# A change to a kernel

A Trainium2 kernel in raw Bass for eight cores. Each change is traced through the code before it is run; then its result is given, and at the end why.

## The inputs

From the reference program:

~~~python
D_MODEL = 1024
BATCH = 8
SEQ = 4096
DEPTH = 1
HEAD_DIM = 64
DIL_GROUPS = ((128, 1), (512, 4), (2048, 16))
DIL_HEADS = 4
DIL_WIDTH = len(DIL_GROUPS) * DIL_HEADS * HEAD_DIM
DIL_OUT = DIL_HEADS * HEAD_DIM
SWA_Q_HEADS = 16
SWA_KV_HEADS = 2
SWA_REP = SWA_Q_HEADS // SWA_KV_HEADS
SWA_WINDOW = 128
SWA_Q_WIDTH = SWA_Q_HEADS * HEAD_DIM
SWA_KV_WIDTH = SWA_KV_HEADS * HEAD_DIM
N_ALIBI_HEADS = SWA_Q_HEADS + len(DIL_GROUPS) * DIL_HEADS
ATTN_BLOCK = 128
SPLIT_SIZES = (DIL_WIDTH, DIL_WIDTH, DIL_WIDTH, SWA_Q_WIDTH, SWA_KV_WIDTH, SWA_KV_WIDTH, D_MODEL, D_MODEL)
SPLIT_POINTS = tuple(sum(SPLIT_SIZES[:i + 1]) for i in range(len(SPLIT_SIZES) - 1))
IN_COLS = sum(SPLIT_SIZES)
N_EXPERTS = 32
TOP_K = 4
D_FF = 1024
SWIGLU_LIMIT = 7.0
SWIGLU_ALPHA = 1.702
MOE_BLOCK = 128
LN_EPS = 1e-5
DEEPNORM_ALPHA = (2 * DEPTH) ** 0.25
DEEPNORM_BETA = (8 * DEPTH) ** -0.25
NEG_INF = -1e30
def setup_inputs(seed: int = 0) -> dict:
    key = jax.random.key(seed)
    ks = jax.random.split(key, 20)
    f32 = jnp.float32
    beta = DEEPNORM_BETA
    col_scale = jnp.concatenate([
        jnp.ones((2 * DIL_WIDTH,), f32), jnp.full((DIL_WIDTH,), beta, f32),
        jnp.ones((SWA_Q_WIDTH + SWA_KV_WIDTH,), f32), jnp.full((SWA_KV_WIDTH,), beta, f32),
        jnp.ones((2 * D_MODEL,), f32)])
    nrm = lambda k, shape: jax.random.normal(k, shape, f32)
    return {
        "x": nrm(ks[0], (BATCH, SEQ, D_MODEL)),
        "w_in": nrm(ks[1], (DEPTH, D_MODEL, IN_COLS)) * (D_MODEL ** -0.5) * col_scale,
        "sinks": 0.5 * nrm(ks[2], (DEPTH, SWA_Q_HEADS)),
        "w_proj_a": nrm(ks[3], (DEPTH, DIL_OUT, D_MODEL)) * (DIL_OUT ** -0.5),
        "w_proj_b": nrm(ks[4], (DEPTH, SWA_Q_WIDTH, D_MODEL)) * (SWA_Q_WIDTH ** -0.5),
        "w_out": nrm(ks[5], (DEPTH, D_MODEL, D_MODEL)) * (D_MODEL ** -0.5) * beta,
        "ln1_g": 1.0 + 0.05 * nrm(ks[6], (DEPTH, D_MODEL)),
        "ln1_b": 0.02 * nrm(ks[7], (DEPTH, D_MODEL)),
        "router_w": nrm(ks[8], (DEPTH, D_MODEL, N_EXPERTS)) * (D_MODEL ** -0.5),
        "router_b": 0.01 * nrm(ks[9], (DEPTH, N_EXPERTS)),
        "w_gate": nrm(ks[10], (DEPTH, N_EXPERTS, D_MODEL, D_FF)) * (D_MODEL ** -0.5),
        "b_gate": 0.02 * nrm(ks[11], (DEPTH, N_EXPERTS, D_FF)),
        "w_up": nrm(ks[12], (DEPTH, N_EXPERTS, D_MODEL, D_FF)) * (D_MODEL ** -0.5),
        "b_up": 0.02 * nrm(ks[13], (DEPTH, N_EXPERTS, D_FF)),
        "w_down": nrm(ks[14], (DEPTH, N_EXPERTS, D_FF, D_MODEL)) * (D_FF ** -0.5) * beta,
        "b_down": 0.02 * nrm(ks[15], (DEPTH, N_EXPERTS, D_MODEL)),
        "ln2_g": 1.0 + 0.05 * nrm(ks[16], (DEPTH, D_MODEL)),
        "ln2_b": 0.02 * nrm(ks[17], (DEPTH, D_MODEL)),
    }
~~~

## The kernel

This version passes the check below. Parts that the changes do not touch are left out, as marked.

~~~python
import numpy as np
from contextlib import ExitStack
import concourse.bass as bass
import concourse.mybir as mybir
from concourse.bass_utils import run_bass_kernel_spmd
F32 = mybir.dt.float32
BF16 = mybir.dt.bfloat16
I32 = mybir.dt.int32
U32 = mybir.dt.uint32
AF = mybir.ActivationFunctionType
ALU = mybir.AluOpType
AX = mybir.AxisListType
S = 4096
D = 1024
NT = S // 128
NCORES = 8
ALPHA = 2.0 ** 0.25
LN_EPS = 1e-5
NEG = -1.0e30
NE = 32
CAP = 640
NB = CAP // 128
SG = CAP // 2
NSLOT = NE * CAP
# ... lines 25 to 29 left out
def host_consts():
# ... lines 31 to 34 left out
    for m, (maxd, scale) in enumerate(MASKS):
# ... lines 36 to 70 left out
class Own:
    def __init__(self, sem):
        self.sem, self.n = sem, 0
    def mark(self, inst):
        inst.then_inc(self.sem, 1)
        self.n += 1
def build():
    nc = bass.Bass("TRN2", target_bir_lowering=False)
    x = nc.dram_tensor("x", [S, D], F32, kind="ExternalInput").ap()
    w_in = nc.dram_tensor("w_in", [D, IN_COLS], F32, kind="ExternalInput").ap()
# ... lines 81 to 83 left out
    out = nc.dram_tensor("out", [S, D], F32, kind="ExternalOutput").ap()
# ... lines 85 to 87 left out
    wpa_d = nc.dram_tensor("w_proj_a", [256, D], F32, kind="ExternalInput").ap()
    wpb_d = nc.dram_tensor("w_proj_b", [D, D], F32, kind="ExternalInput").ap()
    wo_d = nc.dram_tensor("w_out", [D, D], F32, kind="ExternalInput").ap()
    lnp_d = nc.dram_tensor("lnp", [128, 4 * D], F32, kind="ExternalInput").ap()
    rw_d = nc.dram_tensor("router_w", [D, 32], F32, kind="ExternalInput").ap()
    rb_d = nc.dram_tensor("rb", [128, 32], F32, kind="ExternalInput").ap()
    cst_d = nc.dram_tensor("cst", [128, 320], F32, kind="ExternalInput").ap()
    wgate_d = nc.dram_tensor("w_gate", [32, D, D], F32, kind="ExternalInput").ap()
    wup_d = nc.dram_tensor("w_up", [32, D, D], F32, kind="ExternalInput").ap()
    wdown_d = nc.dram_tensor("w_down", [32, D, D], F32, kind="ExternalInput").ap()
    bgu_d = nc.dram_tensor("bgu", [128, 512], F32, kind="ExternalInput").ap()
    bdn_d = nc.dram_tensor("b_down", [32, D], F32, kind="ExternalInput").ap()
    y32_d = nc.dram_tensor("y32_scratch", [S, D], F32, kind="ExternalOutput").ap()
    xs_d = nc.dram_tensor("xs_scratch", [NSLOT, D], BF16, kind="ExternalOutput").ap()
    ys_d = nc.dram_tensor("ys_scratch", [NSLOT + 128, D], BF16, kind="ExternalOutput").ap()
    gs_d = nc.dram_tensor("gs_scratch", [NSLOT, 1], F32, kind="ExternalOutput").ap()
    gT_d = nc.dram_tensor("gT_scratch", [32, S], F32, kind="ExternalOutput").ap()
    es = ExitStack()
    with es:
        def sb(name, shape, dt, st=es):
            return st.enter_context(nc.sbuf_tensor("sb_" + name, shape, dt))
        def ps(name, shape, dt, st=es):
            return st.enter_context(nc.psum_tensor("ps_" + name, shape, dt))
        def sem(name):
            return es.enter_context(nc.semaphore(name))
# ... lines 113 to 119 left out
        idx_all = sb("idx_all", [128, NT * 4], I32)
        gate_all = sb("gate_all", [128, NT * 4], F32)
        cst = sb("cst", [128, 320], F32)
        utri, ones_f, iota_e, ebase = cst[:, 0:128], cst[:, 128:256], cst[:, 256:288], cst[:, 288:320]
        W0 = sb("W0", [128, 8192], BF16)
        OT0 = sb("OT0", [128, 5120], BF16)
        XM = sb("XM", [128, 36864], BF16)
        xm = XM[:].rearrange("p (c t) -> p c t", c=8)
        xT, mT = xm[:, :, 512:S + 512], xm[:, :, 0:S]
        v_own = Own(sem("v_own"))
# ... lines 130 to 132 left out
        with ExitStack() as p1:
            negd = sb("negd", [128, 4, 256], F32, p1)
            QT = [sb("QT%d" % i, [128, S + 128], BF16, p1) for i in range(2)]
            KT = [sb("KT0", [128, S], BF16, p1), OT0]
            V = [sb("V%d" % i, [128, NT, 2, 65], BF16, p1) for i in range(2)]
            wq = [sb("wq%d" % i, [128, 8, 128], BF16, p1) for i in range(2)]
            wk = [sb("wk%d" % i, [128, 8, 128], BF16, p1) for i in range(2)]
            wv = [sb("wv%d" % i, [128, 8, 128], BF16, p1) for i in range(2)]
            bias = [sb("bias%d" % i, [128, 2, 512], F32, p1) for i in range(2)]
            tmp = [sb("tmp%d" % i, [128, 2, 512], F32, p1) for i in range(2)]
            PT = [sb("PT%d" % i, [128, 2, 512], BF16, p1) for i in range(4)]
            ob = [sb("ob%d" % i, [128, 4, 2, 64], BF16, p1) for i in range(2)]
            raw = [sb("raw%d" % i, [128, 2, 2, 65], F32, p1) for i in range(3)]
            den = [sb("den%d" % i, [128, 2, 2], F32, p1) for i in range(2)]
            minus = sb("minus", [128, 4, 2], F32, p1)
            with ExitStack() as p0:
                xb = [sb("xb%d" % i, [128, 4, D], BF16, p0) for i in range(2)]
                pst = [ps("pst%d" % i, [128, 1024], BF16, p0) for i in range(4)]
            nd = [sb("nd%d" % i, [128, 4, 3, 2, 65], F32, p1) for i in range(2)]
            oc = [sb("oc%d" % i, [128, 4, 2, 64], BF16, p1) for i in range(2)]
            pS = [ps("pS%d" % i, [128, 2, 512], F32, p1) for i in range(2)]
            pj = [ps("pj%d" % i, [128, 512], F32, p1) for i in range(2)]
            pO = [ps("pO%d" % i, [128, 2, 2, 65], F32, p1) for i in range(2)]
# ... lines 156 to 171 left out
        def sp_1(e):
# ... lines 173 to 175 left out
            for u in range(NU):
# ... lines 177 to 189 left out
                elif g > 0:
                    i = nd - 1
                    r = DIL[g]
                    nbs = NT // r
# ... lines 194 to 202 left out
        def pool_1(e):
# ... lines 204 to 224 left out
            def bias_of(j):
# ... lines 226 to 228 left out
                for h in range(2):
                    for kb in range(2):
                        m = e.tensor_scalar(out=bias[j % 2][:, h, kb * 256:(kb + 1) * 256], in0=negd[:, g, :],
                                            scalar1=float(slopes_of(g, p)[h]), scalar2=None, op0=ALU.mult)
                m.then_inc(s1_bias, 1)
            def sums_in(i):
                pp, t = i // 8, i % 8
                if i == 0:
                    e.wait_ge(s0_tr, NT)
# ... lines 238 to 244 left out
            def combine(i):
# ... lines 246 to 248 left out
                p_own.mark(e.tensor_tensor(out=b[:, :, 0, :, :], in0=b[:, :, 0, :, :], in1=b[:, :, 1, :, :], op=ALU.add))
                e.wait_ge(p_own.sem, p_own.n)
                p_own.mark(e.tensor_tensor(out=b[:, :, 0, :, :], in0=b[:, :, 0, :, :], in1=b[:, :, 2, :, :], op=ALU.add))
# ... lines 252 to 254 left out
                p_own.mark(e.tensor_tensor(out=b[:, :, 0, :, 64], in0=b[:, :, 0, :, 64], in1=minus[:], op=ALU.pow))
                e.wait_ge(p_own.sem, p_own.n)
                p_own.mark(e.tensor_tensor(out=oc[i % 2][:], in0=b[:, :, 0, :, 0:64],
# ... lines 258 to 263 left out
            p_own.mark(e.memset(minus[:], -1.0))
# ... lines 265 to 297 left out
        def pe_1(e):
# ... lines 299 to 308 left out
            def group(n):
# ... lines 310 to 329 left out
                else:
                    r = 1 if j < 0 else DIL[JOBS[j][0]]
                    nbs = NT // r
# ... lines 333 to 352 left out
            def values(u):
                j, t = u // 16, u % 16
                g = JOBS[j][0]
                nbs = NT // DIL[g]
# ... lines 357 to 399 left out
        def place_of(n):
# ... lines 401 to 406 left out
            dst = QT[j % 2] if kind == "Q" else KT[d]
            if r == 1:
                return dst[:, tg * 512:(tg + 1) * 512], pj[n % 2][:]
            w = 512 // r
            return (dst[:, 0:S].rearrange("p (r m) -> p r m", r=r)[:, :, tg * w:(tg + 1) * w],
                    pj[n % 2][:].rearrange("p (m r) -> p r m", r=r))
        def act_1(e):
            def take(n):
                e.wait_ge(s1_pj, n + 1)
                dst, src = place_of(n)
                e.copy(out=dst, in_=src).then_inc(s1_pja, 1)
# ... lines 418 to 449 left out
        def dve_1(e):
            def take(n):
                e.wait_ge(s1_pj, n + 1)
                dst, src = place_of(n)
                e.tensor_copy(out=dst, in_=src).then_inc(s1_pjv, 1)
            def turned(tg):
                for k in (1, 3):
                    i = tg * 4 + k
                    e.wait_ge(s0_tr, i + 1)
                    e.tensor_copy(out=xT[:, :, i * 128:(i + 1) * 128], in_=pst[k][:].rearrange("p (c t) -> p c t", c=8)).then_inc(s0_ev, 1)
            def result(u):
                p, t = JOBS[u // 16][1], u % 16
                ns = outs(u)[1]
                i = (ns - 1) // 2
                b = u % 2
                e.wait_ge(s1_pv, u + 1)
                v_own.mark(e.tensor_tensor(out=den[b][:], in0=pO[b][:, :, :, 64],
                                           in1=esink[:, p, :].unsqueeze(1).to_broadcast([128, 2, 2]), op=ALU.add))
                e.wait_ge(v_own.sem, v_own.n)
                v_own.mark(e.reciprocal(out=den[b][:], in_=den[b][:]))
                e.wait_ge(v_own.sem, v_own.n)
                if i >= 2 and t % 2 == 0:
                    e.wait_ge(d_ob[i % 2], 16 * (i // 2))
                e.tensor_tensor(out=ob[i % 2][:, t % 2 * 2:t % 2 * 2 + 2, :, :], in0=pO[b][:, :, :, 0:64],
                                in1=den[b][:].unsqueeze(3).to_broadcast([128, 2, 2, 64]), op=ALU.mult).then_inc(s1_ov, 1)
            e.wait_ge(d_ident, 16)
            e.tensor_copy(out=identb[:], in_=ident[:]).then_inc(s1_set, 1)
            turned(0)
            for tg in range(8):
                if tg + 1 < 8:
                    turned(tg + 1)
                for n in range(3 * tg, 3 * tg + 3):
                    if not by_act(n):
                        take(n)
            e.wait_ge(s1_esink, 1)
            for u in range(NU + 2):
                if u < NU:
                    j = u // 16
                    w = width(JOBS[j][0])
                    if u % 16 == 0:
                        e.wait_ge(s1_bias, j + 1)
                    e.wait_ge(s1_sc, u + 1)
                    if u >= 2:
                        e.wait_ge(s1_exp, u - 1)
                    e.tensor_tensor(out=tmp[u % 2][:, :, 0:w], in0=pS[u % 2][:, :, 0:w], in1=bias[j % 2][:, :, 0:w],
                                    op=ALU.add).then_inc(s1_add, 1)
                    for n in groups_at(u):
                        if not by_act(n):
                            take(n)
                if u >= 2 and JOBS[(u - 2) // 16][0] == 0:
                    result(u - 2)
        NSL = 8 * NT // 4
        pW = ExitStack()
        W = [W0] + [sb("W%d" % i, [128, 8192], BF16, pW) for i in range(1, 5)]
        def quarter(q, kind):
            n = 3 * q + kind
            w, m = (0, n) if n < 3 else (1 + (n - 3) // 4, (n - 3) % 4)
            return W[w][:, m * 2048:(m + 1) * 2048].rearrange("p (c f) -> p c f", c=8)
        wga, wgb, wpb = [[quarter(q, kind) for q in range(4)] for kind in range(3)]
        wpa = W0[:, 6144:8192].rearrange("p (c f) -> p c f", c=2)
        wo = W[4][:].rearrange("p (c f) -> p c f", c=8)
        oT = [OT0[:].rearrange("p (c t) -> p c t", c=10), W[3][:, 2048:7168].rearrange("p (c t) -> p c t", c=10)]
        NYB = 3
        with ExitStack() as p2:
            rw = sb("rw", [128, 8, 32], F32, p2)
            rb = sb("rb", [128, 32], F32, p2)
            ln1 = sb("ln1", [128, 2, 1024], F32, p2)
            sa = sb("sa", [128, 512], F32, p2)
            sb_ = sb("sb", [128, 512], F32, p2)
            xz = [sb("xz%d" % i, [128, D], F32, p2) for i in range(4)]
            ybf = [W[3][:, 7168:8192]] + [sb("ybf%d" % i, [128, D], BF16, p2)[:] for i in range(1, NYB)]
            yT = sb("yT", [128, 8, 128], F32, p2)
            stats = sb("stats", [128, 12], F32, p2)
            mv = [sb("mv%d" % i, [128, 4], F32, p2) for i in range(2)]
            nhalf = sb("nhalf", [128, 1], F32, p2)
            lg = sb("lg", [128, 32], F32, p2)
            top8 = sb("top8", [128, 8], F32, p2)
            idx8 = sb("idx8", [128, 8], U32, p2)
            idxf = [sb("idxf%d" % i, [128, 4], F32, p2) for i in range(2)]
            mask = sb("mask", [128, 32], F32, p2)
            slotf = sb("slotf", [128, 32], F32, p2)
            ovf = sb("ovf", [128, 32], F32, p2)
            lim = sb("lim", [128, 32], F32, p2)
            CNT = sb("CNT", [128, 32], F32, p2)
            oh = sb("oh", [128, 4, 4, 32], F32, p2)
            j4 = sb("j4", [128, 4, 32], F32, p2)
            gd = sb("gd", [128, 4, 32], F32, p2)
            gts = oh[0:32, :, :, :].rearrange("p t k x -> p (t k x)")
            slotk = sb("slotk", [128, 4, 4], F32, p2)
            okk = sb("okk", [128, 4, 4], F32, p2)
            e16 = sb("e16", [128, 4, 4], F32, p2)
            s4 = sb("s4", [128, 4], F32, p2)
            GA, GB, PA, PB, Z0, Z1, TB, CL = [ps("B%d" % i, [128, 512], F32, p2) for i in range(8)]
        d_c2, d_wpa, d_wo2 = sem("d_c2"), sem("d_wpa"), sem("d_wo2")
        d_w2 = [sem("d_w2_%d" % i) for i in range(4)]
        d_oT = [sem("d_oT%d" % i) for i in range(2)]
        d_x2 = [sem("d_x2_%d" % i) for i in range(4)]
        d_y32 = [sem("d_y32_%d" % i) for i in range(4)]
        d_xs2 = [sem("d_xs2_%d" % i) for i in range(NYB)]
        d_gs2, d_gts = sem("d_gs2"), sem("d_gts")
        s2_ga, s2_gb, s2_pa, s2_pb, s2_o, s2_rt, s2_lg, s2_ps, s2_gt = (sem("s2_" + n) for n in (
            "ga", "gb", "pa", "pb", "o", "rt", "lg", "ps", "gt"))
        s2_sa, s2_sb, s2_yTe, s2_yb, s2_e, s2_gts = (sem("s2_" + n) for n in ("sa", "sb", "yTe", "yb", "e", "gts"))
        s2_ma, s2_mb, s2_z, s2_var, s2_y, s2_mask, s2_dif, s2_clr, s2_idx, s2_gate, s2_gd = (sem("s2_" + n) for n in (
# ... lines 554 to 559 left out
        def tile_at(s, first):
            t = s - first
            return t // 2 if t >= 0 and t % 2 == 0 and t // 2 < NT else None
# ... lines 563 to 574 left out
        def pool_2w(e):
            for q in range(1, 4):
                quarter_in(e, q)
            for hf in range(2):
                hs = slice(hf * 512, (hf + 1) * 512)
# ... lines 580 to 589 left out
        def sp_2(e):
# ... lines 591 to 597 left out
            for s in range(NSLOTS):
# ... lines 599 to 602 left out
                if T is not None:
                    e.wait_ge(s2_y, T + 1)
                    e.dma_start(out=y32_d[T * 128:(T + 1) * 128, :], in_=xz[T % 4][:]).then_inc(d_y32[T % 4], 16)
                T = tile_at(s, 5)
                if T is not None:
                    x_in2(T)
                k = group_at(s, GT_AT)
                if k is not None:
                    e.wait_ge(s2_gts, k + 1)
                    e.dma_start(out=gT_d[:, k * 512:(k + 1) * 512], in_=gts).then_inc(d_gts, 16)
# ... lines 613 to 615 left out
        def pe_2(e):
# ... lines 617 to 640 left out
            def output(t):
                T, hf = t // 2, t % 2
# ... lines 643 to 648 left out
                for dc in range(8):
                    m = e.matmul(out=(Z0, Z1)[hf][:], lhsT=mT[:, dc, T * 128:(T + 1) * 128], rhs=wo[:, dc, hf * 512:(hf + 1) * 512],
                                 start=(dc == 0), stop=(dc == 7))
                m.then_inc(s2_o, 1)
            def router_tr(t):
                T, hf = t // 2, t % 2
                if hf == 0:
# ... lines 656 to 659 left out
                if k is not None:
                    e.wait_ge(s2_gts, k + 1)
                for c4 in range(4):
                    c = hf * 4 + c4
# ... lines 664 to 676 left out
            def gates_tr(k):
                e.wait_ge(s2_gd, k + 1)
                e.wait_ge(s2_yTe, min(8 * k + GT_AT - Y_AT, 2 * NT))
# ... lines 680 to 682 left out
            for s in range(NSLOTS):
# ... lines 684 to 686 left out
                if k is not None:
# ... lines 688 to 690 left out
                if 0 <= s - 8 < 2 * NT:
                    output(s - 8)
                T = tile_at(s, LOGITS_AT)
                if T is not None:
                    logits(T)
                if 0 <= s - Y_AT < 2 * NT:
                    router_tr(s - Y_AT)
                T = tile_at(s, POS_AT)
                if T is not None:
                    pos(T)
        def act_2(e):
            for s in range(NSLOTS):
                k = group_at(s, GT_AT)
                if k is not None:
# ... lines 705 to 708 left out
                if s < NSL:
                    for bank, done, dst, mine in ((GA, s2_ga, sa, s2_sa), (GB, s2_gb, sb_, s2_sb)):
# ... lines 711 to 713 left out
                        e.activation(out=dst[:], in_=bank[:], func=AF.Sigmoid).then_inc(mine, 1)
                t = s - Y_AT
                if 0 <= t < 2 * NT:
                    T, hf = t // 2, t % 2
                    e.wait_ge(s2_rt, t + 1)
                    if T >= 1 and hf == 0:
                        e.wait_ge(s2_lg, T)
                    e.copy(out=yT[:, hf * 4:(hf + 1) * 4, :], in_=TB[:].rearrange("p (c t) -> p c t", c=4)).then_inc(s2_yTe, 1)
                T = tile_at(s, CAST_AT)
                if T is not None:
# ... lines 724 to 727 left out
                if k is not None:
                    e.wait_ge(s2_dif, k + 1)
                    e.activation(out=e16[:], in_=e16[:], func=AF.Exp).then_inc(s2_e, 1)
        def dve_2(e):
            def own(inst):
                v_own.mark(inst)
                e.wait_ge(v_own.sem, v_own.n)
# ... lines 735 to 738 left out
            def choose(T):
                e.wait_ge(s2_lg, T + 1)
                own(e.tensor_tensor(out=lg[:], in0=CL[:, 0:32], in1=rb[:], op=ALU.add))
                own(e.max(out=top8[:], in_=lg[:]))
                e.tensor_scalar(out=mask[:], in0=lg[:], scalar1=top8[:, 3:4], scalar2=None, op0=ALU.is_ge).then_inc(s2_mask, 1)
                own(e.max_index(out=idx8[:], in_max=top8[:], in_values=lg[:]))
                own(e.tensor_copy(out=idxf[T % 2][:], in_=idx8[:, 0:4]))
                d = e.tensor_scalar(out=e16[:, T % 4, :], in0=top8[:, 0:4], scalar1=top8[:, 0:1], scalar2=None, op0=ALU.subtract)
                if T % 4 == 3:
                    d.then_inc(s2_dif, 1)
            def positions(T):
                e.wait_ge(s2_ps, T + 1)
                e.tensor_tensor(out=slotf[:], in0=CL[:, 32:64], in1=CNT[:], op=ALU.add)
                own(e.tensor_tensor(out=CNT[:], in0=CL[:, 64:96], in1=CNT[:], op=ALU.add))
                e.tensor_tensor(out=ovf[:], in0=slotf[:], in1=lim[:], op=ALU.is_ge).then_inc(s2_clr, 1)
            def place(T):
# ... lines 755 to 757 left out
                own(e.scalar_tensor_tensor(out=slotf[:], in0=ovf[:], scalar=1.0e6, in1=slotf[:], op0=ALU.mult, op1=ALU.add))
                own(e.tensor_tensor(out=oh[:, T % 4, :, :], in0=iota_e.unsqueeze(1).to_broadcast([128, 4, 32]),
                                    in1=idxf[T % 2][:].unsqueeze(2).to_broadcast([128, 4, 32]), op=ALU.is_equal))
                own(e.tensor_tensor(out=j4[:], in0=oh[:, T % 4, :, :], in1=slotf[:].unsqueeze(1).to_broadcast([128, 4, 32]), op=ALU.mult))
                own(e.reduce_sum(out=slotk[:, T % 4, :], in_=j4[:], axis=AX.X))
                e.tensor_scalar(out=idx_all[:, T * 4:(T + 1) * 4], in0=slotk[:, T % 4, :], scalar1=float(NSLOT), scalar2=None,
                                op0=ALU.min).then_inc(s2_idx, 1)
            def gates(k):
                ga = gate_all[:, k * 16:(k + 1) * 16].rearrange("p (t k) -> p t k", t=4)
                e.wait_ge(s2_e, k + 1)
                own(e.reduce_sum(out=s4[:], in_=e16[:], axis=AX.X))
                own(e.reciprocal(out=s4[:], in_=s4[:]))
                own(e.tensor_tensor(out=e16[:], in0=e16[:], in1=s4[:].unsqueeze(2).to_broadcast([128, 4, 4]), op=ALU.mult))
                own(e.tensor_scalar(out=okk[:], in0=slotk[:], scalar1=float(NSLOT), scalar2=None, op0=ALU.is_lt))
                e.tensor_tensor(out=ga, in0=e16[:], in1=okk[:], op=ALU.mult).then_inc(s2_gate, 1)
                e.wait_ge(s2_gate, k + 1)
                own(e.tensor_tensor(out=oh[:], in0=oh[:], in1=ga.unsqueeze(3).to_broadcast([128, 4, 4, 32]), op=ALU.mult))
# ... lines 775 to 777 left out
            def residual(t):
                T, hf = t // 2, t % 2
                hs = slice(hf * 512, (hf + 1) * 512)
                if hf == 0:
                    e.wait_ge(d_x2[T % 4], 16 * (T // 4 + 1))
                e.wait_ge(s2_o, t + 1)
                e.scalar_tensor_tensor(out=xz[T % 4][:, hs], in0=xz[T % 4][:, hs], scalar=float(ALPHA), in1=(Z0, Z1)[hf][:],
                                       op0=ALU.mult, op1=ALU.add).then_inc(s2_z, 1)
            def norm(T):
# ... lines 787 to 789 left out
                own(e.bn_stats(out=stats[:, 6:12], in_=z[:, 512:1024]))
                own(e.bn_aggr(out=m[:, 0:2], in_=stats[:, 0:12]))
                e.tensor_scalar(out=m[:, 2:3], in0=m[:, 1:2], scalar1=LN_EPS, scalar2=None, op0=ALU.add).then_inc(s2_var, 1)
                own(e.scalar_tensor_tensor(out=z[:], in0=z[:], scalar=m[:, 0:1], in1=ln1[:, 0, :],
                                           op0=ALU.subtract, op1=ALU.mult))
            for s in range(NSLOTS):
                if s == 8:
                    e.wait_ge(d_c2, 16 * 4)
                    e.tensor_copy(out=CNT[:], in_=ebase)
                    own(e.tensor_scalar(out=lim[:], in0=ebase, scalar1=float(CAP), scalar2=None, op0=ALU.add))
                Tp = tile_at(s, PLACE_AT)
                if Tp is not None:
                    positions(Tp)
                T = tile_at(s, POS_AT)
                if T is not None:
# ... lines 805 to 810 left out
                if T is not None:
# ... lines 812 to 817 left out
                if 0 <= t < 2 * NT:
# ... lines 819 to 821 left out
                if Tp is not None:
                    place(Tp)
                k = group_at(s, GATE_AT)
                if k is not None:
                    gates(k)
        def weights_out(e, n):
            e.wait_ge(s2_gate, n // 16 + 1)
            e.indirect_dma_start(
                out=gs_d[:, :], out_offset=bass.IndirectOffsetOnAxis(ap=idx_all[:, n:n + 1], axis=0),
                in_=gate_all[:, n:n + 1], in_offset=None, bounds_check=BC[0], oob_is_err=False).then_inc(d_gs2, 16)
        BC = []
        def pool_2(e):
# ... lines 834 to 836 left out
            p_own.mark(e.memset(nhalf[:], -0.5))
            e.wait_ge(p_own.sem, p_own.n)
            sent = 0
            for s in range(NSLOTS):
                T = tile_at(s, Y_AT)
                if T is not None:
# ... lines 843 to 848 left out
                                    op=ALU.add).then_inc(s2_add, 1)
                T = tile_at(s, PLACE_AT + 1)
                if T is not None:
                    e.wait_ge(s2_idx, T + 1)
                    e.wait_ge(s2_yb, T + 1)
                    for k in range(4):
                        e.indirect_dma_start(
                            out=xs_d[:, :], out_offset=bass.IndirectOffsetOnAxis(ap=idx_all[:, T * 4 + k:T * 4 + k + 1], axis=0),
                            in_=ybf[T % NYB], in_offset=None, bounds_check=bc, oob_is_err=False).then_inc(d_xs2[T % NYB], 16)
                elif s > GT_AT:
                    while sent < min(SENT, 2 * (s - GT_AT + 1)):
                        weights_out(e, sent)
                        sent += 1
                if s in (NSL - 6, NSL - 4, NSL - 2, NSL):
                    e.wait_ge(s2_pb, s)
                    if s == NSL - 6:
                        load(e, 0, wgt, wgate_d, d_wg, 0)
                    elif s == NSL - 4:
                        load(e, 0, wup, wup_d, d_wu, 0)
                    elif s == NSL - 2:
                        load(e, 0, wup, wup_d, d_wu, 1)
                    else:
                        load(e, 0, wgt, wgate_d, d_wg, 1)
            for hf in range(2):
                load(e, 0, wdn, wdown_d, d_wd, hf)
            for i in range(NYB):
                e.wait_ge(d_xs2[i], 64 * len(range(i, NT, NYB)))
        def pool_2e(e):
            for n in range(SENT, 4 * NT):
                weights_out(e, n)
        with ExitStack() as p4:
            W.append(sb("W5", [128, 8192], BF16, p4))
            bgu = sb("bgu", [128, 512], F32, p4)
            zrow = sb("zrow", [128, D], BF16, p4)
            gsl = [sb("gsl%d" % i, [128, NB], F32, p4) for i in range(3)]
            gtt = [sb("gtt%d" % i, [128, SG], F32, p4) for i in range(2)]
            sgm = [sb("sgm%d" % i, [128, SG], F32, p4) for i in range(2)]
            ubt = [sb("ubt%d" % i, [128, SG], F32, p4) for i in range(2)]
            ysb = [sb("ysb%d" % i, [128, D], BF16, p4) for i in range(4)]
            pT = [ps("pT%d" % i, [128, 1024], BF16, p4) for i in range(2)]
            pG = [ps("pG%d" % i, [128, 512], F32, p4) for i in range(2)]
            pU = [ps("pU%d" % i, [128, 512], F32, p4) for i in range(2)]
            pY = [ps("pY%d" % i, [128, 512], F32, p4) for i in range(2)]
        wgt, wup, wdn = ([W[i][:].rearrange("p (c f) -> p c f", c=8) for i in two] for two in ((0, 3), (1, 5), (2, 4)))
        xsT = [XM[:, i * 5120:(i + 1) * 5120].rearrange("p (c t) -> p c t", c=8) for i in range(2)]
        xs = [XM[:, i * 5120:(i + 1) * 5120].rearrange("p (n d) -> p n d", n=NB) for i in (2, 3)]
        hT = XM[:, 4 * 5120:5 * 5120].rearrange("p (c t) -> p c t", c=8)
# ... lines 896 to 910 stand in the diff
        def load2(e, e_, dst, src, d):
            load(e, e_, dst, src, d, 0)
            load(e, e_, dst, src, d, 1)
        def sp_3(e):
            e.dma_start(out=bgu[:], in_=bgu_d).then_inc(d_bgu, 16)
# ... lines 916 to 948 stand in the diff
                    e.dma_start(out=ys_d[n * 128:(n + 1) * 128, :], in_=ysb[n % 4][:]).then_inc(d_ys[n % 4], 16)
            for i in range(4):
                e.wait_ge(d_ys[i], 16 * (NE * NB // 4))
# ... lines 952 to 958 stand in the diff
                    e.wait_ge(s3_Te, n - 1)
                for dc in range(8):
# ... lines 961 to 972 stand in the diff
                    ss, q = slice(sgi * SG, (sgi + 1) * SG), e_ * 16 + n
                    if q >= 2:
                        e.wait_ge(s3_gt, q - 1)
                    for dc in range(8):
                        m = e.matmul(out=pG[n % 2][:, 0:SG], lhsT=wgt[par][:, dc, fc * 128:(fc + 1) * 128],
                                     rhs=xsT[par][:, dc, ss], start=(dc == 0), stop=(dc == 7))
                    m.then_inc(s3_G, 1)
                    if n == 0:
                        e.wait_ge(d_wu[par], 32 * (e_ // 2 + 1))
                    if q >= 2:
                        e.wait_ge(s3_ub, q - 1)
                    for dc in range(8):
                        m = e.matmul(out=pU[n % 2][:, 0:SG], lhsT=wup[par][:, dc, fc * 128:(fc + 1) * 128],
                                     rhs=xsT[par][:, dc, ss], start=(dc == 0), stop=(dc == 7))
                    m.then_inc(s3_U, 1)
                    if n in TURN_AT and e_ + 1 < NE:
                        turn(e_ + 1, TURN_AT.index(n))
                e.wait_ge(d_wd[par], 32 * (e_ // 2 + 1))
                for blk in range(NB):
                    n = e_ * NB + blk
                    e.wait_ge(s3_h, e_ * 16 + (8 if blk < 2 else 16))
                    for hf in range(2):
                        if n >= 1:
                            e.wait_ge(s3_ya, 2 * n - 1 + hf)
                        for fc in range(8):
                            m = e.matmul(out=pY[hf][:], lhsT=hT[:, fc, blk * 128:(blk + 1) * 128],
                                         rhs=wdn[par][:, fc, hf * 512:(hf + 1) * 512], start=(fc == 0), stop=(fc == 7))
# ... lines 1000 to 1012 stand in the diff
                    q = e_ * 16 + n
                    e.wait_ge(s3_gt, q + 1)
                    if q >= 2:
                        e.wait_ge(s3_gs, q - 1)
                    e.activation(out=sgm[n % 2][:], in_=gtt[n % 2][:], func=AF.Sigmoid, scale=1.702).then_inc(s3_sg, 1)
                    if n in TURN_AT and e_ + 1 < NE:
                        turned(e_ + 1, TURN_AT.index(n))
                e.wait_ge(d_gsl[e_ % 3], 16 * (e_ // 3 + 1))
                for blk in range(NB):
                    n = e_ * NB + blk
                    if n >= 4:
                        e.wait_ge(d_ys[n % 4], 16 * (n // 4))
                    for hf in range(2):
                        e.wait_ge(s3_Y, 2 * n + 1 + hf)
                        e.activation(out=ysb[n % 4][:, hf * 512:(hf + 1) * 512], in_=pY[hf][:], func=AF.Copy,
                                     scale=gsl[e_ % 3][:, blk:blk + 1]).then_inc(s3_ya, 1)
        def dve_3(e):
            def product(q):
                n = q % 16
                sgi, fc = n // 8, n % 8
                e.wait_ge(s3_gs, q + 1)
                e.wait_ge(s3_ub, q + 1)
                if q >= 16 and n == 0:
# ... lines 1036 to 1041 stand in the diff
            e.wait_ge(v_own.sem, v_own.n)
            for e_ in range(NE):
                for n in range(17):
                    q = e_ * 16 + n
                    if n < 16:
                        col = e_ * 8 + n % 8
                        e.wait_ge(s3_G, q + 1)
                        if q >= 2:
                            e.wait_ge(s3_h, q - 1)
                        e.tensor_scalar(out=gtt[n % 2][:], in0=pG[n % 2][:, 0:SG], scalar1=bgu[:, col:col + 1], scalar2=7.0,
                                        op0=ALU.add, op1=ALU.min).then_inc(s3_gt, 1)
                        e.wait_ge(s3_U, q + 1)
                        e.tensor_scalar(out=ubt[n % 2][:], in0=pU[n % 2][:, 0:SG], scalar1=bgu[:, 256 + col:257 + col],
# ... lines 1055 to 1060 stand in the diff
            load2(e, 1, wdn, wdown_d, d_wd)
            for e_ in range(NE):
                for n in range(16):
                    q = e_ * 16 + n
                    e.wait_ge(s3_sg, q + 1)
                    e.tensor_tensor(out=gtt[n % 2][:], in0=gtt[n % 2][:], in1=sgm[n % 2][:], op=ALU.mult).then_inc(s3_gs, 1)
                    if n == 2 and 1 <= e_ < NE - 1:
                        e.wait_ge(s3_Y, e_ * NB * 2)
                        load2(e, e_ + 1, wdn, wdown_d, d_wd)
                if e_ + 2 < NE:
                    e.wait_ge(s3_U, (e_ + 1) * 16)
                    load2(e, e_ + 2, wgt, wgate_d, d_wg)
# ... lines 1073 to 1079 stand in the diff
            ot = [sb("ot%d" % i, [128, D], F32, p5) for i in range(2)]
            stats2 = sb("stats2", [128, 12], F32, p5)
# ... lines 1082 to 1099 stand in the diff
                    e.wait_ge(s4_o, j + 1)
                    e.dma_start(out=out[j * 128:(j + 1) * 128, :], in_=ot[j % 2][:]).then_inc(d_out[j % 2], 16)
            for i in range(2):
                e.wait_ge(d_out[i], 16 * 16)
        def pool_4(e):
# ... lines 1105 to 1130 stand in the diff
                v_own.mark(inst)
                e.wait_ge(v_own.sem, v_own.n)
            def finish(i):
                mv = mv2[i % 2]
                e.wait_ge(s4_sq, i + 1)
                if i >= 1:
                    e.wait_ge(s4_o, i)
                e.reciprocal(out=mv[:, 2:3], in_=mv[:, 3:4])
                own(e.scalar_tensor_tensor(out=tn[:], in0=z2[i % 2][:], scalar=mv[:, 0:1], in1=ln2[:, 0, :],
                                           op0=ALU.subtract, op1=ALU.mult))
                if i >= 2:
                    e.wait_ge(d_out[i % 2], 16 * (i // 2))
                e.scalar_tensor_tensor(out=ot[i % 2][:], in0=tn[:], scalar=mv[:, 2:3], in1=ln2[:, 1, :],
                                       op0=ALU.mult, op1=ALU.add).then_inc(s4_o, 1)
            e.wait_ge(d_ln2, 16)
# ... lines 1146 to 1153 stand in the diff
                own(e.bn_stats(out=stats2[:, 6:12], in_=z2[i % 2][:, 512:1024]))
                own(e.bn_aggr(out=mv[:, 0:2], in_=stats2[:, 0:12]))
                e.tensor_scalar(out=mv[:, 2:3], in0=mv[:, 1:2], scalar1=LN_EPS, scalar2=None, op0=ALU.add).then_inc(s4_var, 1)
                if i >= 1:
                    finish(i - 1)
            finish(NT - 1)
        def act_4(e):
            for i in range(NT):
                mv = mv2[i % 2]
                e.wait_ge(s4_var, i + 1)
                e.activation(out=mv[:, 3:4], in_=mv[:, 2:3], func=AF.Sqrt).then_inc(s4_sq, 1)
        def tensor(e):
            pe_1(e)
            barrier(e, 1)
            pe_2(e)
            barrier(e, 2)
            pe_3(e)
            barrier(e, 3)
            pe_4(e)
        def scalar(e):
            act_1(e)
            barrier(e, 1)
            act_2(e)
            barrier(e, 2)
            act_3(e)
            barrier(e, 3)
            act_4(e)
        def vector(e):
            dve_1(e)
            barrier(e, 1)
            dve_2(e)
            barrier(e, 2)
            dve_3(e)
            barrier(e, 3)
            dve_4(e)
        def gpsimd(e):
            pool_1(e)
            barrier(e, 1)
            pool_2w(e)
            pool_2(e)
            barrier(e, 2)
            pool_2e(e)
            pool_3(e)
            barrier(e, 3)
            pool_4(e)
        def sync(e):
            sp_1(e)
# ... lines 1201 to 1207 left out
        block = es.enter_context(nc.Block())
# ... lines 1209 to 1215 left out
def kernel(**inputs):
# ... lines 1217 to 1224 left out
    lnp = np.concatenate([np.broadcast_to(f(k)[None, :], (128, D)) for k in ("ln1_g", "ln1_b", "ln2_g", "ln2_b")], axis=1)
# ... lines 1226 to 1232 left out
    cst[:, 288:320] = (np.arange(32, dtype=np.float32) * CAP)[None, :]
# ... lines 1234 to 1245 left out
~~~

## The check

Each version is built for the chip and then run in the instruction-level simulator with its race detector on. The run must end, and the outputs must be finite and agree with the reference within bounds. A version can fail by a data race, a semaphore race, a deadlock, NaN or inf, wrong values, a read of memory that it has not written, or a refusal by the build. The simulator fills memory that was never written with NaN and refuses most reads of bytes that still belong to an earlier tile.

## Change 1, to the kernel above

~~~diff
--- before.py
+++ after.py
@@ -896,15 +896,18 @@
         d_bgu, d_zrow = sem("d_bgu"), sem("d_zrow")
         d_wg, d_wu, d_wd = ([sem("d_%s%d" % (n, i)) for i in range(2)] for n in ("wg", "wu", "wd"))
         d_xs = [sem("d_xs%d" % i) for i in range(2)]
-        d_xsT = [sem("d_xsT%d" % i) for i in range(2)]
         d_gsl = [sem("d_gsl%d" % i) for i in range(3)]
         d_ys = [sem("d_ys%d" % i) for i in range(4)]
         s3_T, s3_Te, s3_G, s3_U, s3_Y = sem("s3_T"), sem("s3_Te"), sem("s3_G"), sem("s3_U"), sem("s3_Y")
         s3_gt, s3_sg, s3_ub, s3_gs, s3_h = (sem("s3_" + n) for n in ("gt", "sg", "ub", "gs", "h"))
         s3_ya, s3_zr = sem("s3_ya"), sem("s3_zr")
-        TURN_AT = (2, 7, 12)
-        NTB = len(TURN_AT)
-        TB0 = NTB * 128
+        d_whole, s3_split, d_yrA = sem("d_whole"), sem("s3_split"), sem("d_yrA")
+        G1, G2 = XM[0:96, 25600:29696], XM[0:96, 29696:33792]
+        B1, B2 = XM[0:96, 33792:34816], XM[0:96, 34816:35840]
+        whole, rest = XM[0:96, 35840:36864].bitcast(F32), OT0[0:96, 4096:5120].bitcast(F32)
+        yrA = [W[i][:].bitcast(F32).rearrange("p (n d) -> p n d", n=4) for i in range(3)]
+        NYA = 4 * len(yrA)
+        TURN_AT = (2, 5, 8, 11, 14)
         def load(e, e_, dst, src, d, hf):
             e.dma_start(out=dst[e_ % 2][:, hf * 4:(hf + 1) * 4, :],
                         in_=src[e_].rearrange("(dc p) f -> p dc f", p=128)[:, hf * 4:(hf + 1) * 4, :]).then_inc(d[e_ % 2], 16)
@@ -916,33 +919,35 @@
             def rows_in(e_):
                 r0 = e_ * CAP
                 if e_ >= 2:
-                    e.wait_ge(s3_T, (e_ - 1) * NTB)
-                e.dma_start(out=xs[e_ % 2][:, 0:NTB, :], in_=xs_d[r0:r0 + TB0, :].rearrange("(n p) d -> p n d", p=128)).then_inc(d_xs[e_ % 2], 16)
+                    e.wait_ge(s3_T, (e_ - 1) * NB)
+                e.dma_start(out=xs[e_ % 2], in_=xs_d[r0:r0 + CAP, :].rearrange("(n p) d -> p n d", p=128)).then_inc(d_xs[e_ % 2], 16)
                 if e_ == 0:
                     e.wait_ge(d_gs2, 64 * NT)
                 if e_ >= 3:
                     e.wait_ge(s3_ya, 2 * (e_ - 2) * NB)
                 e.dma_start(out=gsl[e_ % 3][:], in_=gs_d[r0:r0 + CAP, :].rearrange("(n p) o -> p (n o)", p=128),
                             allow_slow_non_contiguous=True).then_inc(d_gsl[e_ % 3], 16)
-            def columns_in(e_):
-                if e_ >= 2:
-                    e.wait_ge(s3_U, (e_ - 1) * 16)
-                e.dma_start_transpose(out=xsT[e_ % 2][:, :, TB0:CAP], in_=xs_d[e_ * CAP + TB0:(e_ + 1) * CAP, :]).then_inc(d_xsT[e_ % 2], 16)
-            columns_in(0)
             rows_in(0)
             rows_in(1)
-            columns_in(1)
             e.wait_ge(s3_zr, 1)
             e.dma_start(out=ys_d[NSLOT:NSLOT + 128, :], in_=zrow[:]).then_inc(d_zrow, 16)
             for e_ in range(NE):
-                if 1 <= e_ < NE - 1:
-                    columns_in(e_ + 1)
                 if e_ + 2 < NE:
                     rows_in(e_ + 2)
                 if e_ == 2:
                     e.dma_start(out=ln2.rearrange("p a d -> p (a d)"), in_=lnp_d[:, 2048:4096]).then_inc(d_ln2, 16)
-                    e.dma_start(out=bdn, in_=bdn_d).then_inc(d_bdn, 16)
-                    e.dma_start(out=gT, in_=gT_d).then_inc(d_bdn, 16)
+                c = e_ - 2
+                if 0 <= c < 10:
+                    if c >= 1:
+                        e.wait_ge(s3_split, c)
+                    src = bdn_d[:, c * 512:(c + 1) * 512] if c < 2 else gT_d[:, (c - 2) * 512:(c - 1) * 512]
+                    for k in range(3):
+                        e.dma_start(out=whole[32 * k:32 * k + 32, :], in_=src).then_inc(d_whole, 16)
+                if e_ == NE - 1:
+                    e.wait_ge(s3_U, (NE - 1) * 16)
+                    e.wait_ge(s3_Y, (NE - 1) * NB * 2)
+                    for i, dst in enumerate(yrA):
+                        e.dma_start(out=dst, in_=y32_d[i * 512:(i + 1) * 512, :].rearrange("(n p) d -> p n d", p=128)).then_inc(d_yrA, 16)
                 for blk in range(NB):
                     n = e_ * NB + blk
                     e.wait_ge(s3_ya, 2 * n + 2)
@@ -952,7 +957,7 @@
             e.wait_ge(d_zrow, 16)
         def pe_3(e):
             def turn(e_, blk):
-                n = e_ * NTB + blk
+                n = e_ * NB + blk
                 if blk == 0:
                     e.wait_ge(d_xs[e_ % 2], 16 * (e_ // 2 + 1))
                 if n >= 2:
@@ -961,12 +966,11 @@
                     m = e.transpose(out=pT[n % 2][:, dc * 128:(dc + 1) * 128],
                                     in_=xs[e_ % 2][:, blk, dc * 128:(dc + 1) * 128], identity=identb[:])
                 m.then_inc(s3_T, 1)
-            for blk in range(NTB):
+            for blk in range(NB):
                 turn(0, blk)
             for e_ in range(NE):
                 par = e_ % 2
-                e.wait_ge(s3_Te, (e_ + 1) * NTB)
-                e.wait_ge(d_xsT[par], 16 * (e_ // 2 + 1))
+                e.wait_ge(s3_Te, (e_ + 1) * NB)
                 e.wait_ge(d_wg[par], 32 * (e_ // 2 + 1))
                 for n in range(16):
                     sgi, fc = n // 8, n % 8
@@ -1000,13 +1004,13 @@
                         m.then_inc(s3_Y, 1)
         def act_3(e):
             def turned(e_, blk):
-                n = e_ * NTB + blk
+                n = e_ * NB + blk
                 e.wait_ge(s3_T, n + 1)
                 if e_ >= 2 and blk == 0:
                     e.wait_ge(s3_U, (e_ - 1) * 16)
                 e.copy(out=xsT[e_ % 2][:, :, blk * 128:(blk + 1) * 128],
                        in_=pT[n % 2][:].rearrange("p (c t) -> p c t", c=8)).then_inc(s3_Te, 1)
-            for blk in range(NTB):
+            for blk in range(NB):
                 turned(0, blk)
             for e_ in range(NE):
                 for n in range(16):
@@ -1036,6 +1040,27 @@
                     e.wait_ge(s3_Y, (q // 16) * NB * 2)
                 e.scalar_tensor_tensor(out=hT[:, fc, sgi * SG:(sgi + 1) * SG], in0=ubt[q % 2][:], scalar=-6.0,
                                        in1=gtt[q % 2][:], op0=ALU.max, op1=ALU.mult).then_inc(s3_h, 1)
+            def own(inst):
+                v_own.mark(inst)
+                e.wait_ge(v_own.sem, v_own.n)
+            def split(c):
+                e.wait_ge(d_whole, 48 * (c + 1))
+                if c < 2:
+                    p1, p2 = B1[:, c * 512:(c + 1) * 512], B2[:, c * 512:(c + 1) * 512]
+                    own(e.tensor_copy(out=p2, in_=whole))
+                    e.tensor_copy(out=p1[0:32, :], in_=p2[0:32, :])
+                    own(e.tensor_tensor(out=rest, in0=whole, in1=p2, op=ALU.subtract))
+                    e.tensor_copy(out=p1[32:64, :], in_=rest[32:64, :])
+                    own(e.tensor_copy(out=p1[64:96, :], in_=rest[64:96, :]))
+                    e.tensor_copy(out=p2[32:64, :], in_=p1[32:64, :])
+                    e.tensor_tensor(out=p1[64:96, :], in0=rest[64:96, :], in1=p1[64:96, :], op=ALU.subtract).then_inc(s3_split, 1)
+                else:
+                    p1, p2 = G1[:, (c - 2) * 512:(c - 1) * 512], G2[:, (c - 2) * 512:(c - 1) * 512]
+                    own(e.tensor_copy(out=p1, in_=whole))
+                    own(e.tensor_tensor(out=rest, in0=whole, in1=p1, op=ALU.subtract))
+                    own(e.tensor_copy(out=p2, in_=rest))
+                    e.tensor_tensor(out=p2[64:96, :], in0=rest[64:96, :], in1=p2[64:96, :], op=ALU.subtract).then_inc(s3_split, 1)
+                e.wait_ge(s3_split, c + 1)
             e.memset(zrow[:], 0.0).then_inc(s3_zr, 1)
             e.wait_ge(d_bgu, 16)
             v_own.mark(e.tensor_scalar(out=bgu[:, 256:512], in0=bgu[:, 256:512], scalar1=1.0, scalar2=None, op0=ALU.add))
@@ -1055,6 +1080,8 @@
                                         scalar2=8.0, op0=ALU.add, op1=ALU.min).then_inc(s3_ub, 1)
                     if n >= 1:
                         product(q - 1)
+                if 0 <= e_ - 2 < 10:
+                    split(e_ - 2)
         def pool_3(e):
             load2(e, 1, wgt, wgate_d, d_wg)
             load2(e, 1, wup, wup_d, d_wu)
@@ -1073,7 +1100,8 @@
                     load2(e, e_ + 2, wup, wup_d, d_wu)
         pW.close()
         with ExitStack() as p5:
-            G = [sb("G%d" % i, [128, 4, D], BF16, p5) for i in range(3)]
+            kept = [sb("kept%d" % i, [128, 8192], BF16, p5) for i in range(1, 3)]
+            G = [sb("G%d" % i, [128, 4, D], BF16, p5) for i in range(4)]
             yr = [sb("yr%d" % i, [128, D], F32, p5) for i in range(3)]
             z2 = [sb("z2_%d" % i, [128, D], F32, p5) for i in range(2)]
             tn = sb("tn", [128, D], F32, p5)
@@ -1082,18 +1110,21 @@
             mv2 = [sb("mv2_%d" % i, [128, 4], F32, p5) for i in range(2)]
             pZ = [ps("pZ%d" % i, [128, 1024], F32, p5) for i in range(2)]
         ln2 = OT0[:, 0:4096].bitcast(F32).rearrange("p (a d) -> p a d", a=2)
-        gT = XM[0:32, 25600:33792].bitcast(F32)
-        bdn = XM[0:32, 33792:35840].bitcast(F32)
-        d_ln2, d_bdn = sem("d_ln2"), sem("d_bdn")
+        d_ln2 = sem("d_ln2")
         d_yr = [sem("d_yr%d" % i) for i in range(3)]
-        d_G = [sem("d_G%d" % i) for i in range(3)]
+        d_G = [sem("d_G%d" % i) for i in range(4)]
+        def y_of(i):
+            if i < NYA:
+                return (W0, kept[0], kept[1])[i // 4][:].bitcast(F32)[:, i % 4 * 1024:(i % 4 + 1) * 1024]
+            return yr[i % 3][:]
         d_out = [sem("d_out%d" % i) for i in range(2)]
         s4_sum, s4_z, s4_var, s4_sq, s4_o = (sem("s4_" + n) for n in ("sum", "z", "var", "sqrt", "o"))
         def sp_4(e):
+            for i in range(NYA, NYA + 3):
+                e.dma_start(out=yr[i % 3][:], in_=y32_d[i * 128:(i + 1) * 128, :]).then_inc(d_yr[i % 3], 16)
             for i in range(NT + 2):
-                if i < NT:
-                    if i >= 3:
-                        e.wait_ge(s4_z, i - 2)
+                if NYA + 3 <= i < NT:
+                    e.wait_ge(s4_z, i - 2)
                     e.dma_start(out=yr[i % 3][:], in_=y32_d[i * 128:(i + 1) * 128, :]).then_inc(d_yr[i % 3], 16)
                 if i >= 2:
                     j = i - 2
@@ -1105,26 +1136,27 @@
             bz = e.alloc_register("bz")
             e.reg_mov(bz, NSLOT)
             for i in range(NT):
-                if i >= 3:
-                    e.wait_ge(s4_sum, i - 2)
+                if i >= 4:
+                    e.wait_ge(s4_sum, i - 3)
                 for k in range(4):
                     e.indirect_dma_start(
-                        out=G[i % 3][:, k, :], out_offset=None, in_=ys_d[:, :],
+                        out=G[i % 4][:, k, :], out_offset=None, in_=ys_d[:, :],
                         in_offset=bass.IndirectOffsetOnAxis(ap=idx_all[:, i * 4 + k:i * 4 + k + 1], axis=0),
-                        bounds_check=bz, oob_is_err=False).then_inc(d_G[i % 3], 16)
+                        bounds_check=bz, oob_is_err=False).then_inc(d_G[i % 4], 16)
         def pe_4(e):
-            e.wait_ge(d_bdn, 32)
+            e.wait_ge(s3_split, 10)
             for i in range(NT):
                 if i >= 2:
                     e.wait_ge(s4_z, i - 1)
                 for hf in range(2):
-                    e.matmul(out=pZ[i % 2][:, hf * 512:(hf + 1) * 512], lhsT=gT[:, i * 128:(i + 1) * 128],
-                             rhs=bdn[:, hf * 512:(hf + 1) * 512], start=True, stop=False)
+                    for tab, b in ((G1, B1), (G2, B2)):
+                        e.matmul(out=pZ[i % 2][:, hf * 512:(hf + 1) * 512], lhsT=tab[:, i * 128:(i + 1) * 128],
+                                 rhs=b[:, hf * 512:(hf + 1) * 512], start=(tab is G1), stop=False)
                     if hf == 0:
-                        e.wait_ge(d_G[i % 3], 64 * (i // 3 + 1))
+                        e.wait_ge(d_G[i % 4], 64 * (i // 4 + 1))
                     for k in range(4):
                         m = e.matmul(out=pZ[i % 2][:, hf * 512:(hf + 1) * 512], lhsT=identb[:],
-                                     rhs=G[i % 3][:, k, hf * 512:(hf + 1) * 512], start=False, stop=(k == 3))
+                                     rhs=G[i % 4][:, k, hf * 512:(hf + 1) * 512], start=False, stop=(k == 3))
                 m.then_inc(s4_sum, 1)
         def dve_4(e):
             def own(inst):
@@ -1146,8 +1178,11 @@
             for i in range(NT):
                 mv = mv2[i % 2]
                 e.wait_ge(s4_sum, i + 1)
-                e.wait_ge(d_yr[i % 3], 16 * (i // 3 + 1))
-                e.scalar_tensor_tensor(out=z2[i % 2][:], in0=yr[i % 3][:], scalar=float(ALPHA), in1=pZ[i % 2][:],
+                if i < NYA:
+                    e.wait_ge(d_yrA, 16 * 3)
+                else:
+                    e.wait_ge(d_yr[i % 3], 16 * ((i - NYA) // 3 + 1))
+                e.scalar_tensor_tensor(out=z2[i % 2][:], in0=y_of(i), scalar=float(ALPHA), in1=pZ[i % 2][:],
                                        op0=ALU.mult, op1=ALU.add).then_inc(s4_z, 1)
                 e.wait_ge(s4_z, i + 1)
                 e.bn_stats(out=stats2[:, 0:6], in_=z2[i % 2][:, 0:512])
~~~

### Trace

1. The diff, hunk by hunk.
- Names: `d_xsT` goes. `d_whole`, `s3_split`, `d_yrA` come, with views `G1`, `G2`, `B1`, `B2`, `whole` in XM, `rest` in OT0, and `yrA` over W[0..2]. `TURN_AT` has five entries.
- sp_3: `rows_in` brings all five blocks and `columns_in` goes. Table chunks go to `whole`, and three y32 loads go into `yrA`.
- pe_3 and act_3: NTB becomes NB.
- dve_3: `own` and `split`.
- p5: `kept1`, `kept2`, a fourth G buffer, and `y_of`.
- sp_4, pool_4, pe_4, dve_4: new counts, and two bf16 table matmuls per half.

2. XM columns: xsT 0–10240, xs 10240–20480, hT 20480–25600, G1 to 29696, G2 to 33792, B1 to 34816, B2 to 35840, `whole` to 36864, exactly the tensor's width. `whole` is 1024 bf16 columns, 512 fp32. `rest` is OT0 4096–5120, while `ln2` holds 0–4096. These views are disjoint.

3. Does xsT still fill? Each expert has five blocks of 128 columns, 640 = CAP. PE waits `s3_Te, (e_ + 1) * NB`, so the removed `d_xsT` wait has nothing left to guard. For expert 2, `turned` waits `s3_U` at 16, the end of expert 0, the last reader of xsT[0]. `rows_in(2)` waits `s3_T` at 5, all reads of xs[0]. pT alternates by n; turn n waits `s3_Te, n - 1`, so block n-2 is out. In the last turn, expert 31, n runs 155–159, and the same waits cover it.

4. Can the split loads deadlock? At sp trip 2, `rows_in(4)` needs `s3_T` at 15, reached when PE turns expert 2 during expert 1. Chunk 0 has no split wait, and DVE meets `split(0)` after its own expert 2. At trip 3 sp waits `s3_split` 1, which DVE posts after `d_whole` 48, already issued by sp. The last chunk, c = 9, is issued at trip 11 after `s3_split` 9, and DVE reaches it after expert 11. Each DVE wait points at an sp trip that needs only the preceding expert's outputs. No cycle closes.

5. Can `d_whole` be met by the wrong loads? Three DMAs add 48 per chunk; the next chunk is issued only after the preceding split's increment. 48 * (c + 1) therefore means all three landed. Reuse of `whole` is safe: its readers end before `s3_split`, since `own` waits on the subtraction.

6. The split arithmetic. For b: p2 = b1 in all rows, p1[0:32] = b1, rest = b - b1, p1[32:64] = b2, p1[64:96] first b2 then rest - b2 = b3, p2[32:64] = b2. Hence B1 = (b1, b2, b3) and B2 = (b1, b2, b1). For g: G1 = (g1, g1, g1), G2 = (g2, g2, g3). The sum is g1(b1+b2+b3) + g2(b1+b2) + g3·b1, accurate to about fp32. Values are not at fault.

7. Is the same-engine order inside `split` held? `p2[32:64]` reads `p1[32:64]`, written one instruction before the marked `p1[64:96]` copy. The wait on that later mark follows both instructions on the strict-FIFO queue, and an intervening DVE op separates writer and reader. The Trainium skill's page on VectorE perf modes says that a semaphore or one intervening DVE op removes the stale read; both stand here. Two-input operands start at the same partition, 0 or 64.

8. The early y32 loads. At `e_ == NE - 1`, sp waits `s3_U` at 496 and `s3_Y` at 310, so experts 0–30 are through all matmuls. Expert 31 is odd and uses W3, W5, W4; W0, W1, W2 served expert 30. No load for expert 32 exists. Each load moves four tiles of 1024 fp32, 16 KiB per partition, equal to 8192 bf16. Three loads raise `d_yrA` to 48, the awaited figure. The final waits on the y32 writes are in left-out lines; nothing printed contradicts them.

9. Phase 4 counts. Initial yr loads are tiles 12, 13, 14 in slots 0, 1, 2. Tile 15 waits `s4_z` 13, so tile 12 is consumed. Tile 15 waits `d_yr[0]` at 32; tile 31, slot 1, waits 16 * 7, its seventh load. G slot 0 at tile 4 waits `s4_sum` 1, and `d_G` 128. pe_4 waits `s3_split` 10, the final value. `start=(tab is G1)` is true once per half, and each half occupies one bank.

10. Space in p5: kept 32768, G 32768, yr 12288, z2 8192, tn 4096, ot 8192, plus small: about 98.4 KB. The printed outer tensors come to 102656 bytes. About 201 KB against about 212,800 leaves near 12 KB for the left-out outer tensors.

11. Who writes the bytes that `y_of` reads, under which name? For tiles 0–3 it returns W0, a tensor of the outer stack, written through `yrA[0]` as W0: closed. For tiles 4–11 it returns `kept[0]` and `kept[1]`. They are created after `pW.close()`, which ends W1 to W4. The whole of phases 4's code has no instruction that writes `kept`; the only writes are the sp_3 DMAs through `W[1]` and `W[2]`.

12. Does the placing rescue it? W1 and W2 were the first allocations of `pW`, made above the outer tensors once p1 was closed, and `kept` are the first in p5 with equal sizes. Stack placing would put kept1 on W1's address, so the numbers would be the intended y32 rows. Yet the bytes then belong to W1, an earlier tensor, when `e.scalar_tensor_tensor(..., in0=y_of(i), ...)` reads them as kept1. The check refuses most reads of bytes that still belong to an earlier tile. If the placing differed, kept would hold unwritten or stale bytes, also a bad read. The printed passing code never carries data across such a rename: W0, OT0, XM sit in the outer stack, and W1–W4 keep one allocation through phases 2 and 3.

13. Weighing. Order, counts, and values close. The one access without a writer under its own name is tile 4's read of `kept[0]` in dve_4, met on every schedule. The forecast is a refused read there. What remains uncertain is whether the simulator's ownership goes by tensor or by bare address; if by address, the rename is harmless and the version should pass.

Verdict before the run: it reads memory that it has not written, or goes out of bounds (chance of passing: 30 in 100).

### Result

The version read memory that it had not written, or went out of bounds.

~~~text
RuntimeError: Attempt to read data for sbuf tensor sb_kept1 (id: 102) accessed memory that's potentially conflicting with
  - sb_W1 (line 108, 
~~~

## Trying a fix

Steps 11 and 12 found this fault. The message's sb_kept1 (id 102) is their `kept[0]`, and sb_W1 is the name under which `yrA[1]` filled it; the text is cut after line 108. The slip repeats for `kept[1]` over W2, so W1 and W2 must outlive `pW`.

~~~diff
--- before.py
+++ after.py
@@ -501,5 +501,5 @@
         NSL = 8 * NT // 4
         pW = ExitStack()
-        W = [W0] + [sb("W%d" % i, [128, 8192], BF16, pW) for i in range(1, 5)]
+        W = [W0] + [sb("W%d" % i, [128, 8192], BF16, es if i < 3 else pW) for i in range(1, 5)]
         def quarter(q, kind):
             n = 3 * q + kind
@@ -1101,5 +1101,4 @@
         pW.close()
         with ExitStack() as p5:
-            kept = [sb("kept%d" % i, [128, 8192], BF16, p5) for i in range(1, 3)]
             G = [sb("G%d" % i, [128, 4, D], BF16, p5) for i in range(4)]
             yr = [sb("yr%d" % i, [128, D], F32, p5) for i in range(3)]
@@ -1116,5 +1115,5 @@
         def y_of(i):
             if i < NYA:
-                return (W0, kept[0], kept[1])[i // 4][:].bitcast(F32)[:, i % 4 * 1024:(i % 4 + 1) * 1024]
+                return W[i // 4][:].bitcast(F32)[:, i % 4 * 1024:(i % 4 + 1) * 1024]
             return yr[i % 3][:]
         d_out = [sem("d_out%d" % i) for i in range(2)]
~~~

W1 and W2 enter the outer stack after p1 has closed and before W3 and W4, so `pW.close()` frees only what lies above them. Tiles 4 to 11 are then read under the name that the DMAs wrote. Space is unchanged, since 32768 bytes of `kept` per partition give way to the same amount of W. Waits and counts are untouched. The remaining risk is a fault in the later tiles that the refused read hid. Chance of passing: 90 in 100.

The patched version passed the check.

The run confirms that tiles 4 to 11 pass when read through `W[1]` and `W[2]`; it was not run on a chip. The patch removes the fault, adds no wait, and keeps the early loads and the split. If kept1 and kept2 lay exactly on W1 and W2, as is likely, the instructions and the bytes they touch are the same as before; the patch then changes only the stack that holds W1 and W2 and the tensor through which tiles 4 to 11 are read, and it is that tensor that the check follows. It gives up nothing per partition in phase 4. Another place would be `pW.close()` after p5, but W1 to W4, the outer tensors and the larger p5 buffers would need 233728 bytes of about 212,800.

## Why change 1 failed

The deciding rule is the check's: it refuses most reads of bytes that still belong to an earlier tile, dve_4's read of `kept[0]` among them. Before the change, phase 4 read its y32 rows through `yr`, which the DMAs of sp_4 filled under that name, so none of these rows crossed `pW.close()` in SBUF.

On a chip the read was likely harmless. The message shows the overlap. Both lists start their stack with tensors of 8192 bf16 columns, so kept1 most likely sits exactly on W1, and dve_4 waits `d_yrA, 16 * 3` before reading. The addresses are not printed and this was not run on a chip.

The trace in hindsight. Steps 11 and 12 decided it, and they hold. Step 13's "the one access" is too narrow: by step 11 the reads of tiles 4 to 11 all lack a writer under their own name, and tile 4's is only the first of these eight. Recounted: `s3_U` 31 × 16 = 496, `s3_Y` 31 × 10 = 310, `d_yr[1]` seven loads by tile 31, outer tensors 102656 bytes, the larger p5 buffers 98304 with `kept` (65536 without it, as counted in the 233728). Step 13's doubt, ownership by tensor or by bare address, is settled: by tensor. Step 12's equal placing was an inference; the overlap with W1 supports it, the exact address remains unprinted. Step 8's final waits on the y32 writes, and step 10's remainder, rested on left-out lines. The patched version keeps the split, counts and early loads that steps 3 to 9 closed.

To carry over. When a change loads data early into a buffer whose allocation closes before the reader runs, check that the read goes through the tensor that was written and is still allocated; a new tensor expected to land on the same bytes has no writer for this check.
